# A change to a kernel

A Trainium2 kernel in raw Bass. Each change is traced through the code before it is run; then its result is given, and at the end why.

## The inputs

From the reference program:

~~~python
D_MODEL = 1024
BATCH = 1
SEQ = 1024
DEPTH = 1
DEC_BATCH = 8
DEC_SEQ = 8
PAST_LEN = 1024
PAGE_SIZE = 128
ATTN_GROUPS = ((128, 1), (512, 4), (2048, 16))
N_ATTN_GROUPS = len(ATTN_GROUPS)
HEADS_PER_GROUP = 8
HEAD_DIM = 64
A_WIDTH = HEADS_PER_GROUP * HEAD_DIM
ATTN_SCALE = HEAD_DIM ** -0.5
SSD_EXPAND = 2
D_INNER = SSD_EXPAND * D_MODEL
SSD_HEAD_DIM = 64
SSD_HEADS = D_INNER // SSD_HEAD_DIM
SSD_GROUPS = 4
SSD_HEADS_PER_GROUP = SSD_HEADS // SSD_GROUPS
SSD_STATE = 128
CONV_W = 4
CONV_DIM = D_INNER + 2 * SSD_GROUPS * SSD_STATE
SSD_CHUNK = 128
D_FF = ((8 * D_MODEL + 3 * 256 - 1) // (3 * 256)) * 256
N_IN = 3 * N_ATTN_GROUPS * A_WIDTH + D_INNER + CONV_DIM + SSD_HEADS + 2 * D_MODEL
RMS_EPS = 1e-6
kernel_name = 'hybrid_dilated_attn_ssd_step'
_drawn_inputs = setup_inputs
def setup_inputs(seed: int = 0) -> dict:
    key = jax.random.key(seed)
    ks = jax.random.split(key, 26)
    f32 = jnp.float32
    nrm = lambda k, shape, scale: jax.random.normal(k, shape, f32) * scale
    kv_shape = lambda w: (DEPTH, DEC_BATCH, min(w, PAST_LEN), 2, HEADS_PER_GROUP, HEAD_DIM)
    dt0 = jnp.exp(jax.random.uniform(ks[9], (DEPTH, SSD_HEADS), f32, np.log(1e-3), np.log(1e-1)))
    return {
        'x_prompt': nrm(ks[0], (BATCH, SEQ, D_MODEL), 1.0),
        'x_sample': nrm(ks[1], (DEC_BATCH, DEC_SEQ, D_MODEL), 1.0),
        'cache_kv_w128': nrm(ks[2], kv_shape(ATTN_GROUPS[0][0]), 1.0),
        'cache_kv_w512': nrm(ks[3], kv_shape(ATTN_GROUPS[1][0]), 1.0),
        'cache_kv_w2048': nrm(ks[4], kv_shape(ATTN_GROUPS[2][0]), 1.0),
        'state_conv': nrm(ks[5], (DEPTH, DEC_BATCH, CONV_W - 1, CONV_DIM), 1.0),
        'state_ssm': nrm(ks[6], (DEPTH, DEC_BATCH, SSD_HEADS, SSD_HEAD_DIM, SSD_STATE), 0.5),
        'pre_mix_norm': 1.0 + nrm(ks[7], (DEPTH, D_MODEL), 0.05),
        'w_in': nrm(ks[8], (DEPTH, D_MODEL, N_IN), D_MODEL ** -0.5),
        'conv_w': nrm(ks[10], (DEPTH, CONV_W, CONV_DIM), CONV_W ** -0.5),
        'conv_b': nrm(ks[11], (DEPTH, CONV_DIM), 0.02),
        'dt_bias': dt0 + jnp.log(-jnp.expm1(-dt0)),
        'a_log': jnp.log(jax.random.uniform(ks[12], (DEPTH, SSD_HEADS), f32, 1.0, 16.0)),
        'd_skip': 1.0 + nrm(ks[13], (DEPTH, SSD_HEADS), 0.1),
        'ssd_norm': 1.0 + nrm(ks[14], (DEPTH, D_INNER), 0.05),
        'w_attn_out': nrm(ks[15], (DEPTH, A_WIDTH, D_MODEL), A_WIDTH ** -0.5),
        'w_ssd_out': nrm(ks[16], (DEPTH, D_INNER, D_MODEL), D_INNER ** -0.5),
        'w_out': nrm(ks[17], (DEPTH, D_MODEL, D_MODEL), D_MODEL ** -0.5),
        'post_mix_norm': 1.0 + nrm(ks[18], (DEPTH, D_MODEL), 0.05),
        'pre_ffn_norm': 1.0 + nrm(ks[19], (DEPTH, D_MODEL), 0.05),
        'w_up': nrm(ks[20], (DEPTH, D_MODEL, 2 * D_FF), D_MODEL ** -0.5),
        'w_down': nrm(ks[21], (DEPTH, D_FF, D_MODEL), D_FF ** -0.5),
        'post_ffn_norm': 1.0 + nrm(ks[22], (DEPTH, D_MODEL), 0.05),
    }
def setup_inputs(seed=0):
    import zlib
    import numpy as np
    out = dict(_drawn_inputs(seed))
    spreads = {}
    factors = {}
    for name, (base, spread) in spreads.items():
        noise = np.random.default_rng([zlib.crc32(name.encode()), seed]).standard_normal(out[name].shape)
        drawn = base * np.exp(spread * noise) if base else spread * noise
        out[name] = jnp.asarray(drawn.astype(out[name].dtype))
    for name, factor in factors.items():
        out[name] = (out[name] * factor).astype(out[name].dtype)
    return out
~~~

## The kernel

This version passes the check below. Parts that the changes do not touch are left out, as marked.

~~~python
from contextlib import ExitStack
import concourse.bass as bass
from concourse import mybir
ACT = mybir.ActivationFunctionType
ALU = mybir.AluOpType
AX = mybir.AxisListType
F32 = mybir.dt.float32
F32R = mybir.dt.float32r
ds = bass.ds
P = 128
D = 1024
KD = D // P
# ... lines 13 to 15 left out
T = SEQ + NS
# ... lines 17 to 24 left out
NJ = AW // P
# ... lines 26 to 30 left out
XT = DI // SG // P
# ... lines 32 to 42 left out
TH = ((0, 368), (368, 736), (736, T))
# ... lines 44 to 50 left out
SSD_USES = 2 + 2 * XT + GT + 1 + KD
U_ATT = U_SSD + SG * SSD_USES
# ... lines 53 to 61 stand in the diff
C_SSD = 1
# ... lines 63 to 70 stand in the diff
          post_mix_norm, pre_ffn_norm, w_up, w_down, post_ffn_norm,
          y_prompt, y_sample, kvp0, kvp1, kvp2, conv_p, ssm_p, kvs0, kvs1, kvs2, conv_s, ssm_s):
    caches, kvp, kvs = (cache0, cache1, cache2), (kvp0, kvp1, kvp2), (kvs0, kvs1, kvs2)
    ctx = ExitStack()
    with ctx:
        def scratch(name, shape):
            return nc.dram_tensor(name, shape, F32, kind="Internal").ap()
        def sem(name):
            return ctx.enter_context(nc.semaphore(name))
        xt_scr = scratch("xt_scr", [P, KD, T])
        ba_scr = scratch("ba_scr", [P, KD, T])
# ... lines 82 to 85 left out
        gate_scr = scratch("gate_scr", [2, KD, P, T])
        o_scr = scratch("o_scr", [NJ, NG, SEQ, 132])
        mk_scr = scratch("mk_scr", [8, 1176])
        base = [1152]
        def at(name, shape, dt=F32, off=None):
            n = 4
            for s in shape[1:]:
                n *= s
            if off is None:
                off = base[0]
                base[0] += (n + 31) // 32 * 32
            return nc.alloc_sbuf_tensor_at(name, shape, dt, offset=off)
        H0 = base[0]
        hH = at("hH", [P, KD, T], F32R)
        hL = at("hL", [P, KD, T], F32R)
# ... lines 101 to 104 left out
        ones = at("ones", [P, P])
# ... lines 106 to 108 left out
        nrm = at("nrm", [P, 48])
        eps = at("eps", [P, 1])
# ... lines 111 to 117 left out
        R1 = base[0]
        base[0] += KD * T * 4
        X0 = base[0]
        base[0] += KD * T * 4
# ... lines 122 to 128 stand in the diff
            for nm, shape, dt in items:
                out.append(at(name + nm, shape, dt, off=o))
# ... lines 131 to 135 left out
        acc8 = at("acc8", [P, KD, T], off=X0)
        (xin,), _ = region(X1, "p0", [("xin", [P, NT, D], F32)])
        (xins, rows48, convrows, strows), _ = region(R1, "p0", [
            ("xins", [NS, D], F32), ("rows48", [48, P], F32), ("convrows", [5, CONVD], F32), ("strows", [24, CONVD], F32)])
        (dtsel, dv, de, du, dl, dr, dcum), o = region(X1, "dt", [
            ("sel", [SH, 16, P], F32)] + [(n, [SH, T], F32) for n in ("v", "e", "u", "l", "r", "c")])
        assert o <= T0
        (tokd, ccd), o = region(R1 + 4096, "dt", [("tok", [P, SG, 9, 4, HG], F32), ("cc", [P, CT, 29], F32)])
        hcol, rhsx = small[0:SH, 0:8], small[0:SH, 8:17]
# ... lines 145 to 150 stand in the diff
        yL = at("yL", [P, XT, T], F32R, off=X1)
        (bc,), o = region(R1, "ssd", [("bc", [P, 2, T], F32)])
# ... lines 153 to 184 left out
        aH = at("aH", [P, NJ, T], F32R, off=R1)
        aL = at("aL", [P, NJ, T], F32R, off=R1 + NJ * T * 4)
# ... lines 187 to 194 left out
        gates = [at("gate_a", [P, KD, T], off=H0), at("gate_b", [P, KD, T], off=H0 + KD * T * 4)]
        m2 = at("m2", [P, KD, T], off=R1)
        x1 = at("x1", [P, KD, T], off=X1)
        uH = [at(f"uH{i}", [P, 2, T], F32R, off=X0 + i * 4 * T * 4) for i in range(2)]
        uL = [at(f"uL{i}", [P, 2, T], F32R, off=X0 + i * 4 * T * 4 + 2 * T * 4) for i in range(2)]
        (yt, wrow, ncb, ncrow, yp0, yp1, yp2, fss), o = region(H0, "fin", [
            ("y", [P, NT + 1, D], F32), ("w", [P, D], F32), ("ncb", [P, CT, 27], F32), ("ncrow", [27, CONVD], F32),
            ("p0", [P, D], F32), ("p1", [P, D], F32), ("p2", [P, D], F32), ("ss", [P, NT + 1, 4], F32)])
        assert o <= H0 + 2 * KD * T * 4
# ... lines 204 to 209 stand in the diff
        TAIL = {**{n: [("x", n)] for n in range(9)}, 9: [("n", 0)], 10: [("f", 0)], 11: [("n", 1)], 12: [("f", 1)], 13: [("n", 2)],
                18: [("f", 2)], 20: [("f", 3)], 22: [("f", 4)], 23: [("f", t) for t in range(5, 9)]}
# ... lines 212 to 214 left out
        w_hi, w_split = sem("w_hi"), sem("w_split")
        g_ready = [sem(f"g_ready{c}") for c in range(3)]
        g_free = [sem(f"g_free{c}") for c in range(3)]
        x_in, par_in, col_in, consts, selfill = sem("x_in"), sem("par_in"), sem("col_in"), sem("consts"), sem("selfill")
        par_ps, par_out, xt_ps, xt_act, xt_dve = sem("par_ps"), sem("par_out"), sem("xt_ps"), sem("xt_act"), sem("xt_dve")
        sq_ready, sq_used, rs_ready = sem("sq_ready"), sem("sq_used"), sem("rs_ready")
        hv_ready, hH_ready, hL_ready = sem("hv_ready"), sem("hH_ready"), sem("hL_ready")
        scr_out = sem("scr_out")
        dt_act, dt_dve, dt_ps, dt_scr = sem("dt_act"), sem("dt_dve"), sem("dt_ps"), sem("dt_scr")
# ... lines 224 to 229 stand in the diff
            return (G if use % 2 == 0 else A)[c][0:rows, 0:TH[c][1] - TH[c][0]]
        def hv(k, c):
            w = TH[c][1] - TH[c][0]
            o = (k % 2) * TH[0][1]
            return sq[k % 4 // 2][:, o:o + w]
        def alone(eng):
            eng.sem_inc(pause, 1)
# ... lines 237 to 241 left out
        mg, mg_exp, mo_ready, mt_ready, aH_ready, aL_ready = sem("mg"), sem("mg_exp"), sem("mo_ready"), sem("mt_ready"), sem("aH_ready"), sem("aL_ready")
        kvn_ps, kvn_ev, kvn_out, mS_in = sem("kvn_ps"), sem("kvn_ev"), sem("kvn_out"), sem("mS_in")
        k_in, v_in, qb_ready, k_fill, kt_dve, kt_act, sc_done = (sem("k_in"), sem("v_in"), sem("qb_ready"), sem("k_fill"),
# ... lines 245 to 251 stand in the diff
        wrow_in, ncb_in, nct_out, yt_dve = sem("wrow_in"), sem("ncb_in"), sem("nct_out"), sem("yt_dve")
# ... lines 253 to 264 left out
        def blocks(gr, i):
# ... lines 266 to 268 left out
                return [i - 4, i]
# ... lines 270 to 276 stand in the diff
        cc_in, tok_in, nc_out = sem("cc_in"), sem("tok_in"), sem("nc_out")
# ... lines 278 to 293 left out
        assert all(sum(n for part in COPIES for g, _, n in part if g == gr) == ROWS[gr] - DS for gr in range(NG))
# ... lines 295 to 299 left out
        wao = w_attn_out[0].rearrange("(k p) n -> p k n", p=P)
        wou = w_out[0].rearrange("(k p) n -> p k n", p=P)
# ... lines 302 to 318 left out
        def stages():
# ... lines 320 to 326 stand in the diff
            yield C_FF + 4 + 60, 1, lambda i: down_chunks(FT // 2 - 1)
        block = ctx.enter_context(nc.Block())
        @block.sync
        def _(sp):
# ... lines 331 to 343 left out
            def load(n, src, kt, w, seq):
                if seq >= RAW - 1:
                    sp.wait_ge(w_split, n - RAW + 2)
                    if not isinstance(n, int):
                        alone(sp)
                sp.dma_start(wraw[seq % RAW][:, 0:kt * w].rearrange("p (k n) -> p k n", k=kt), src)\
                    .then_inc(raw_in[seq % RAW], 16)
            for s in unit_out:
                sp.sem_inc(s, 1)
# ... lines 353 to 401 left out
            def load_rest(dst, b, kv, s):
                sp.dma_start(dst[:, 1:5, :], caches[1][0, ds(b, 1), :, kv].rearrange("b (t p) h e -> p (b t) (h e)", p=P)).then_inc(s, 16)
                for t in range(4):
                    rows = caches[2][0, ds(b, 1), 256 * t:256 * t + 256, kv].rearrange("b (a i) h e -> (b a) i (h e)", i=16)
                    sp.dma_start(dst[:, 5 + t, :], rows[:, 0:DS, :]).then_inc(s, 16)
            for stage, (first, rounds, chunks) in enumerate(stages()):
                per = len(chunks(0))
                if stage == 2:
# ... lines 410 to 432 left out
                    sp.wait_ge(kvn_out, 16 * 6)
# ... lines 434 to 439 stand in the diff
                        load_k(b + 2)
# ... lines 441 to 468 stand in the diff
                    continue
                with sp.Fori(0, rounds) as i:
                    for k, (src, kt, w) in enumerate(chunks(i)):
                        load(i * per + (first + k), src, kt, w, first + k)
                        if stage == 1 and k >= 4:
                            copy_part(i * 2 + (k - 4) // 7, (k - 4) % 7)
                        if stage == 1 and k == 3:
# ... lines 476 to 483 left out
            for c in range(3):
                sp.wait_ge(g_ready[c], U_LAST - KD)
            sp.dma_start(ncb[:, :, :], nc_scr.rearrange("t p n -> p t n")).then_inc(ncb_in, 16)
            sp.dma_start(wrow[:, :], post_ffn_norm.partition_broadcast(P).rearrange("p a d -> p (a d)")).then_inc(wrow_in, 16)
            for t in range(NT + 1):
# ... lines 489 to 493 left out
                dst = y_prompt[0, t * P:(t + 1) * P, :] if t < NT else y_sample.rearrange("b s d -> (b s) d")
                sp.dma_start(dst, yt[0:r, t, :]).then_inc(y_out, 16)
            sp.wait_ge(copies, 16 * DB * sum(len(part) for part in COPIES))
# ... lines 497 to 501 left out
        def _(pool):
# ... lines 503 to 524 left out
            def split(n, u, kt, w, seq, guard=True):
                a, b, k = wraw[seq % RAW], seq % SPL, kt * w
                pool.wait_ge(raw_in[seq % RAW], raw_count(n, seq))
                if guard:
                    pool.wait_ge(g_ready[2], u)
                alone(pool)
                pool.tensor_copy(wH[b][:, 0:k], a[:, 0:k]).then_inc(w_hi, 1)
                pool.wait_ge(w_hi, n + 1)
                pool.tensor_tensor(wL[b][:, 0:k], a[:, 0:k], wH[b][:, 0:k].bitcast(F32), ALU.subtract).then_inc(w_split, 1)
# ... lines 534 to 558 left out
            SG_W = 2 + 2 * XT + GT
            with pool.Fori(0, SG) as g:
                for k in range(SSD_CH):
                    kt = KD if k < SG_W else XT
# ... lines 563 to 622 left out
                ins.then_inc(qb_ready, 1)
                pool.wait_ge(qb_ready, b + 1)
# ... lines 625 to 637 stand in the diff
            with pool.Fori(0, 5) as i:
                for t in range(12):
                    kt, w = (2, 512) if t % 6 >= 4 else (KD, P)
                    u = ends[t - 3] if t >= 3 else t - 2
                    split(i * 12 + (C_FF + 4 + t), i * 24 + (U_FF + 4 + u), kt, w, C_FF + 4 + t)
            for t in range(2):
                split(C_FF + 64 + t, U_FF + 124 - 8 + 4 * t, 2, 512, C_FF + 64 + t)
            for t in range(7):
                pool.wait_ge(job_act, JOBS.index(("x", t)) + 1)
                pool.wait_ge(fprod_done, t + 1)
                pool.tensor_tensor(yt[:, t, :], yt[:, t, :], yprod[t % 3][:, :], ALU.add).then_inc(yt_done, 1)
        @block.scalar
        def _(act):
            def evac(c, u, pieces):
                act.wait_ge(g_ready[c], u)
                for k, (dst, src) in enumerate(pieces):
                    ins = act.copy(dst, src)
                ins.then_inc(g_free[c], 1)
            def squares(src, n, base, used, before=None):
                for f in range(n):
                    if before:
                        before(f)
                    if f >= 2:
                        act.wait_ge(sq_used, used + f - 1)
                    act.activation(sq[f % 2][:, :], src[:, f, :], ACT.Square).then_inc(sq_ready, 1)
            def roots(n, u, before=None):
                for c in range(3):
                    if before:
                        before(c)
                    act.wait_ge(g_ready[c], u)
                    act.activation(cols(rs, c), gap(c), ACT.Sqrt, bias=eps[:, 0:1], scale=1.0 / (n * P))\
                       .then_inc(g_free[c], 1)
            def halves(base):
                k = 0
                for c in range(3):
                    for f in range(KD):
                        act.wait_ge(hv_ready, base + k + 1)
                        act.copy(cols(hH[:, f, :], c), hv(k, c)).then_inc(hH_ready, 1)
                        k += 1
# ... lines 677 to 715 left out
            with act.Fori(0, SG) as g:
                def conv_silu(m):
                    act.wait_ge(conv_dve, g * 18 + 3 * m + 3)
                    dst = conv_dst(m)
# ... lines 720 to 754 left out
                for m in range(6):
# ... lines 756 to 770 left out
                    act.activation(cacc[:, 0:CWID - 3], cr[:, 3:CWID], ACT.Identity,
                                   bias=ccg[:, m, 28:29], scale=ccg[:, m, 27:28]).then_inc(conv_act, 1)
# ... lines 773 to 840 left out
            def qkv_part(j, gr, i):
                k, c = i // 3, i % 3
                u = j * 9 + (U_ATT + gr * 3 + k + 1)
                dst = qkv[gr][k]
# ... lines 845 to 850 left out
            def unit(j, gr, nxt):
                n = j * 24 + 8 * gr
                for i in range(NT + 1):
                    if i < NT:
# ... lines 855 to 857 left out
                        kt = k_tile(gr, i)
# ... lines 859 to 864 left out
                        for s in range(2):
                            ins = act.activation(sbuf[i % 2][:, s, 0:w], sbuf[i % 2][:, s, 0:w], ACT.Exp, scale=-1.0,
                                                 bias=obuf[gr][:, i, 128 + s:129 + s], accum_out=obuf[gr][:, i, 130 + s:131 + s])
# ... lines 868 to 879 left out
            for j in range(NJ):
# ... lines 881 to 883 left out
                for i in range(2):
                    act.copy(aH[:, j, 512 * i:512 * i + 512], A[2 * (j % 2) + i][:, :]).then_inc(aH_ready, 1)
            for gr in range(NG):
# ... lines 887 to 889 left out
                for kv in range(2):
                    act.copy(kvn[:, kv, :], A[kv][0:NS, :]).then_inc(kvn_ev, 1)
            def keys_in(b):
                for j in range(NJ):
                    for i in (1, 2):
# ... lines 895 to 898 left out
                        act.copy(ktr[j % 2][:, lo:hi], A[(3 * j + i) % 4][:, 0:hi - lo]).then_inc(kt_act, 1)
            def expo(b):
                act.wait_ge(sm_dve, b * 3 + 1)
                act.activation(sS[:, :], sS[:, :], ACT.Exp, scale=-1.0, bias=nm3[:, 3:4], accum_out=sden[:, 0:1]).then_inc(sm_exp, 1)
            def probs_in(b):
                act.wait_ge(sp_ready, b + 1)
                act.copy(pts[:, 8, :], A[1][:, 0:NS])
                act.copy(pts[0:24, 9, :], A[1][0:24, NS:2 * NS]).then_inc(spt_act, 1)
# ... lines 907 to 911 left out
                expo(b + 1)
# ... lines 913 to 937 stand in the diff
                        act.activation(cols(sq[i], c), gff(c, 2 * i + 1), ACT.Silu).then_inc(g_free[c], 1)
                    for c in range(3):
                        act.wait_ge(g_free[c], u + 2 * i + 2)
                    act.copy(uH[par][:, i, :], sq[i][:, :]).then_inc(uH_ready, 1)
            k_even = [True]
# ... lines 943 to 949 stand in the diff
            for k, (kind, t) in enumerate(JOBS):
# ... lines 951 to 953 left out
                if kind == "x":
                    act.copy(yt[0:r, t, 0:512], b0[0:r, :])
                    act.copy(yt[0:r, t, 512:D], b1[0:r, :]).then_inc(job_act, 1)
                elif kind == "n":
                    act.copy(ncrow[:, D * t:D * t + 512], b0[0:27, :])
                    act.copy(ncrow[:, D * t + 512:D * t + D], b1[0:27, :]).then_inc(job_act, 1)
# ... lines 960 to 963 left out
                else:
# ... lines 965 to 968 left out
                    act.activation(junk[0:r, 512:D], b1[0:r, :], ACT.Square, accum_out=fss[0:r, t, 1:2]).then_inc(job_act, 1)
                    act.wait_ge(job_act, k + 1)
                    act.activation(fss[0:r, t, 2:3], fss[0:r, t, 1:2], ACT.Identity, bias=eps[0:r, 0:1], scale=1.0 / D).then_inc(fss_step, 1)
                    act.wait_ge(fss_step, 2 * t + 1)
                    act.activation(fss[0:r, t, 3:4], fss[0:r, t, 0:1], ACT.Sqrt, bias=fss[0:r, t, 2:3], scale=1.0 / D).then_inc(fss_step, 1)
        @block.vector
        def _(dve):
            def norm_halves(src, w, u, rbase, base):
                steps = [(c, f) for c in range(3) for f in range(KD)]
                def low(k):
                    c, f = steps[k]
                    dve.wait_ge(hH_ready, base + k + 1)
                    dve.tensor_tensor(cols(hL[:, f, :], c), hv(k, c), cols(hH[:, f, :], c).bitcast(F32),
                                      ALU.subtract).then_inc(hL_ready, 1)
                for k, (c, f) in enumerate(steps):
                    if f == 0:
                        dve.wait_ge(g_free[c], u)
                        dve.reciprocal(cols(rs, c), cols(rs, c)).then_inc(rs_ready, 1)
                        dve.wait_ge(rs_ready, rbase + c + 1)
                    dve.scalar_tensor_tensor(out=hv(k, c), in0=cols(src[:, f, :], c), scalar=nrm[:, w + f:w + f + 1],
                                             in1=cols(rs, c), op0=ALU.mult, op1=ALU.mult).then_inc(hv_ready, 1)
                    if k >= 1:
                        low(k - 1)
                low(len(steps) - 1)
# ... lines 993 to 1042 left out
            with dve.Fori(0, SG) as g:
# ... lines 1044 to 1174 left out
                def scale(c):
# ... lines 1176 to 1223 left out
            for j in range(NJ):
# ... lines 1225 to 1246 left out
                for i in range(2):
                    dve.wait_ge(aH_ready, 2 * j + i + 1)
                    part = slice(512 * i, 512 * i + 512)
# ... lines 1250 to 1256 left out
            def softmax(b):
# ... lines 1258 to 1260 left out
                for c, (lo, hi) in enumerate(((0, 152), (152, 664), (664, 1176))):
                    dve.wait_ge(g_ready[c], u)
                    alone(dve)
                    dve.tensor_tensor_reduce(sS[:, lo:hi], G[c][0:NS, 0:hi - lo], maskS[:, lo:hi], -ASC, 3e38,
                                             ALU.add, ALU.min, nm3[:, c:c + 1]).then_inc(g_free[c], 1)
                for c in range(3):
                    dve.wait_ge(g_free[c], u)
                dve.tensor_reduce(nm3[:, 3:4], nm3[:, 0:3], AX.X, ALU.min).then_inc(sm_dve, 1)
                dve.wait_ge(sm_exp, b + 1)
                dve.reciprocal(sden[:, 1:2], sden[:, 0:1]).then_inc(sm_dve, 1)
                dve.wait_ge(sm_dve, b * 3 + 2)
                dve.tensor_scalar(sS[:, :], sS[:, :], sden[:, 1:2], None, ALU.mult).then_inc(sm_dve, 1)
# ... lines 1273 to 1290 left out
            out_in(DB - 1)
# ... lines 1292 to 1323 stand in the diff
                    for c in range(3):
                        dve.wait_ge(g_free[c], u + 2 * i + 1)
                        dve.wait_ge(g_ready[c], u + 2 * i + 2)
                        dve.tensor_tensor(cols(sq[i], c), cols(sq[i], c), gff(c, 2 * i + 2), ALU.mult).then_inc(g_free[c], 1)
                    dve.wait_ge(uH_ready, k * 2 + i + 1)
                    dve.tensor_tensor(uL[par][:, i, :], sq[i][:, :], uH[par][:, i, :].bitcast(F32), ALU.subtract).then_inc(uL_ready, 1)
            def collect(u):
                for m in range(KD):
# ... lines 1332 to 1338 stand in the diff
                collect(i * 24 + (U_FF + 8))
                hidden(i * 2 + 2, 0, i * 24 + (U_FF + 16))
                collect(i * 24 + (U_FF + 20))
            def out_rows(t):
# ... lines 1343 to 1345 left out
                dve.reciprocal(fss[0:r, t, 2:3], fss[0:r, t, 3:4]).then_inc(frs_done, 1)
# ... lines 1347 to 1353 left out
            def out_add(t):
# ... lines 1355 to 1357 left out
                dve.tensor_tensor(yt[0:r, t, :], yt[0:r, t, :], yprod[t % 3][0:r, :], ALU.add).then_inc(yt_dve, 1)
            after = {12: 0, 14: 1, 20: 2, 22: 3}
            for n, (c, m) in enumerate(LAST):
                dve.wait_ge(g_ready[c], U_LAST + m + 1)
                dve.tensor_tensor(cols(m2[:, m, :], c), cols(m2[:, m, :], c), RING[n % 4][:, 0:TH[c][1] - TH[c][0]],
                                  ALU.add).then_inc(g_free[c], 1)
# ... lines 1364 to 1371 left out
        def _(pe):
            def bank(c, u):
                pe.wait_ge(g_free[c], u - 1)
            def product(c, u, slot, kt, w, m0, mw, mH, mL, first=False):
                if not first:
                    bank(c, u)
                into(gap(c, mw), c, slot, kt, w, m0, mw, mH, mL)
            def into(dst, c, slot, kt, w, m0, mw, mH, mL):
                last = None
                for k in range(kt):
                    hi = wH[slot][:, k * w + m0:k * w + m0 + mw]
                    lo = wL[slot][:, k * w + m0:k * w + m0 + mw]
                    pe.matmul(dst, hi, cols(mH[:, k, :], c), start=k == 0, stop=False)
                    pe.matmul(dst, hi, cols(mL[:, k, :], c), start=False, stop=False)
                    last = pe.matmul(dst, lo, cols(mH[:, k, :], c), start=False, stop=k == kt - 1)
                last.then_inc(g_ready[c], 1)
            def sums(n, u, base, first=False):
                for f in range(n):
                    pe.wait_ge(sq_ready, base + f + 1)
                    for c in range(3):
                        if f == 0 and not first:
                            bank(c, u)
                        mm = pe.matmul(gap(c), ones[:, :], cols(sq[f % 2], c), start=f == 0, stop=f == n - 1)
                        if f == n - 1:
                            mm.then_inc(g_ready[c], 1)
                        elif c == 2:
                            mm.then_inc(sq_used, 1)
# ... lines 1399 to 1612 left out
            def scores(b):
                first = isinstance(b, int)
# ... lines 1615 to 1675 left out
            pe.sem_inc(aS_out, 1)
            scores(0)
            with pe.Fori(0, DB - 1) as b:
                scores(b + 1)
# ... lines 1680 to 1703 stand in the diff
                pe.wait_ge(uL_ready, k * 2 + 4)
                for i in range(2):
                    pe.wait_ge(w_split, n + i + 2)
                    for m in range(4):
# ... lines 1708 to 1714 stand in the diff
                up(i * 12 + (C_FF + 10), i * 24 + (U_FF + 16), C_FF + 10)
                down(i * 12 + (C_FF + 14), i * 24 + (U_FF + 20), C_FF + 14, i * 2 + 1, 1)
            done = []
            def job(kind, t):
# ... lines 1719 to 1721 left out
                if k == 0:
                    for c in range(3):
                        pe.wait_ge(g_free[c], U_LAST)
# ... lines 1725 to 1733 left out
                else:
                    src = x1 if kind == "x" else m2
                    if kind == "f":
                        for c in range(3):
                            if TH[c][0] < t * P + r:
                                pe.wait_ge(g_free[c], U_LAST + KD)
# ... lines 1740 to 1744 left out
            for n, (c, m) in enumerate(LAST):
# ... lines 1746 to 1750 left out
                else:
                    cp, mp = LAST[n - 4]
# ... lines 1753 to 1778 left out
~~~

## The check

Each version is built for the chip and then run in the instruction-level simulator with its race detector on. The run must end, and the outputs must be finite and agree with the reference within bounds. A version can fail by a data race, a semaphore race, a deadlock, NaN or inf, wrong values, a read of memory that it has not written, or a refusal by the build. The simulator fills memory that was never written with NaN and refuses most reads of bytes that still belong to an earlier tile. The race detector takes semaphore waits and drains, with what follows from them, as order. Queue order serves between TensorE's matmuls and transposes, except in the row-tile case below; on another engine it does not order a compute instruction's write after an earlier compute instruction's read, whatever the distance. It also counts as data races, when nothing orders them, two engines on one PSUM bank and 32-partition quadrant, reads included; two matmuls from different row tiles of one tiling mode into one bank and quadrant; and two Pool instructions in which different Q7 cores both read or both write the same 16 partitions, the cores being counted from each operand's start partition. A wait on an engine's compute instruction covers its earlier compute instructions. Most reads of SBUF or PSUM bytes last written under another tensor's name are refused, padding included.

## Change 1, to the kernel above

~~~diff
--- before.py
+++ after.py
@@ -53,9 +53,7 @@
 U_SAM = U_ATT + NJ * NG * 3
 U_PROJ = U_SAM + DB
 U_OUT = U_PROJ + KD
-U_NORME = U_OUT + KD + 1
-U_NORMF = U_NORME + 1
-U_FF = U_NORMF
+U_FF = U_OUT + KD
 FF_USES = 4 + KD
 U_LAST = U_FF + (FT // 2 - 1) * FF_USES + 4
 C_DT = 0
@@ -63,8 +61,8 @@
 SSD_CH = 2 + 2 * XT + GT + KD // 2
 C_ATT = C_SSD + SG * SSD_CH
 C_PROJ = C_ATT + NJ * NG * 3
-C_OUT = C_PROJ + KD
-C_FF = C_OUT + KD
+C_OUT = C_PROJ + 3 * (KD // 2)
+C_FF = C_OUT + 3 * KD
 RAW, SPL = 2, 3
 def trunk(nc, x_prompt, x_sample, cache0, cache1, cache2, state_conv, state_ssm, pre_mix_norm, w_in,
           conv_w, conv_b, dt_bias, a_log, d_skip, ssd_norm, w_attn_out, w_ssd_out, w_out,
@@ -122,7 +120,7 @@
         X1 = base[0]
         base[0] += 2 * XT * T * 4
         T0 = base[0]
-        base[0] += 3 * T * 4
+        base[0] += 9 * TH[0][1] * 4
         assert base[0] <= nc.sbuf_usable_end, base[0]
         def region(start, name, items):
             out, o = [], start
@@ -145,6 +143,8 @@
         dskg, sng, eclg = small[:, 32:36], small[:, 36:40], small[:, 40:72].rearrange("p (a b) -> p a b", b=DB)
         sq = [at(f"sq{i}", [P, T], off=T0 + i * T * 4) for i in range(2)]
         rs = at("rs", [P, T], off=T0 + 2 * T * 4)
+        sE1, sqE0, sqE1, sqF0, sqF1, sE0, sF, hv0, hv1 = [at(f"mid{i}", [P, TH[0][1]], off=T0 + i * TH[0][1] * 4) for i in range(9)]
+        sE, sqE, sqF, hvb = [sE0, sE1], [sqE0, sqE1], [sqF0, sqF1], [hv0, hv1]
         xs = at("xs", [P, XT, T], off=X1)
         zs = at("zs", [P, XT, T], off=X1 + XT * T * 4)
         yH = at("yH", [P, XT, T], F32R, off=X1 + XT * T * 4)
@@ -204,6 +204,7 @@
         yprod = [yp0, yp1, yp2]
         ps = [ctx.enter_context(nc.psum_tensor(f"ps{i}", [P, 512], F32)) for i in range(8)]
         G, A = ps[0:3], ps[3:8]
+        RING6 = [G[0], G[1], G[2], A[0], A[1], A[2]]
         RING = [G[0], G[1], G[2], A[0]]
         PAIR = [(A[1], A[2]), (A[3], A[4])]
         LAST = [(c, m) for c in range(3) for m in range(KD)]
@@ -224,6 +225,8 @@
         pause = sem("pause")
         def gap(c, rows=P):
             return G[c][0:rows, 0:TH[c][1] - TH[c][0]]
+        def cols3(a, c):
+            return a[:, :, TH[c][0]:TH[c][1]]
         def cols(a, c):
             return a[:, TH[c][0]:TH[c][1]]
         def gff(c, use, rows=P):
@@ -245,7 +248,7 @@
                                                                 sem("kt_dve"), sem("kt_act"), sem("sc_done"))
         sm_dve, sm_exp, sp_ready, spt_dve, spt_act, spv_ready, aS_out = (sem("sm_dve"), sem("sm_exp"), sem("sp_ready"), sem("spt_dve"),
                                                                         sem("spt_act"), sem("spv_ready"), sem("aS_out"))
-        ba_in, xt_in, x1_done, facc_zero = sem("ba_in"), sem("xt_in"), sem("x1_done"), sem("facc_zero")
+        xt_in, x1_done, facc_zero = sem("xt_in"), sem("x1_done"), sem("facc_zero")
         v_done, uH_ready, uL_ready, add_done = sem("v_done"), sem("uH_ready"), sem("uL_ready"), sem("add_done")
         job_ready, job_act, fss_step, frs_done, fprod_done, yt_done, y_out = (
             sem("job_ready"), sem("job_act"), sem("fss_step"), sem("frs_done"), sem("fprod_done"), sem("yt_done"), sem("y_out"))
@@ -270,7 +273,9 @@
             return [i]
         def k_tile(gr, i):
             return {0: i - 7, 1: i - 4, 2: i}[gr] if i >= (7, 4, 0)[gr] else None
-        mix_in = [sem(f"mix_in{m}") for m in range(KD)]
+        gates_in, ba_in = sem("gates_in"), [sem(f"ba_in{c}") for c in range(3)]
+        essum_step, esum_ready, rsE_act, rsE_ready, x1_mul = sem("essum_step"), sem("esum_ready"), sem("rsE_act"), sem("rsE_ready"), sem("x1_mul")
+        sqF_ready, fssum_step, fsum_ready, rsF_act, rsF_ready = sem("sqF_ready"), sem("fssum_step"), sem("fsum_ready"), sem("rsF_act"), sem("rsF_ready")
         gate_out = [sem(f"gate_out{c}") for c in range(3)]
         mix_step = sem("mix_step")
         pad_ready, conv_act, conv_dve, conv_done = sem("pad_ready"), sem("conv_act"), sem("conv_dve"), sem("conv_done")
@@ -320,7 +325,6 @@
             yield C_DT, 1, lambda i: [(win[:, :, DT0:DT0 + SH], KD, SH)]
             yield C_SSD, SG, ssd_chunks
             yield C_ATT, NJ // 2, lambda i: att_chunks(2 * i) + att_chunks(2 * i + 1)
-            yield C_OUT, 1, lambda i: [(wou[:, :, m * P:(m + 1) * P], KD, P) for m in range(KD)]
             yield C_FF, 1, lambda i: up_chunks(0)
             yield C_FF + 4, 5, lambda i: (up_chunks(2 * i + 1) + down_chunks(2 * i)
                                           + up_chunks(2 * i + 2) + down_chunks(2 * i + 1))
@@ -434,6 +438,12 @@
                     load_v(0)
                     sp.wait_ge(k_fill, 12)
                     load_k(1)
+                    for c in range(3):
+                        sp.wait_ge(g_ready[c], U_SAM)
+                        sp.wait_ge(gate_out[c], 32 * KD + 1)
+                    for m in range(KD):
+                        for k in range(2):
+                            sp.dma_start(gates[k][:, m, :], gate_scr[k, m]).then_inc(gates_in, 16)
                     with sp.Fori(0, DB - 2) as b:
                         sp.wait_ge(k_fill, b * 12 + 24)
                         alone(sp)
@@ -441,28 +451,25 @@
                         sp.wait_ge(spv_ready, b + 1)
                         alone(sp)
                         load_v(b + 1)
-                    for m in range(2):
-                        load(C_PROJ + m, wao[:, :, m * P:(m + 1) * P], NJ, P, C_PROJ + m)
+                    def load_proj(n):
+                        m = n % (KD // 2)
+                        load(C_PROJ + n, wao[:, :, m * 2 * P:(m + 1) * 2 * P], NJ, 2 * P, C_PROJ + n)
+                    for n in range(2):
+                        load_proj(n)
                     sp.wait_ge(spv_ready, DB - 1)
                     load_v(DB - 1)
-                    for q in gate_out:
-                        sp.wait_ge(q, 32 * KD + 1)
-                    sp.wait_ge(g_ready[2], U_PROJ - 1)
-                    for m in range(2):
-                        for k in range(2):
-                            sp.dma_start(gates[k][:, m, :], gate_scr[k, m]).then_inc(mix_in[m], 16)
                     sp.wait_ge(spv_ready, DB)
-                    for m in range(KD):
-                        if m >= 2:
-                            for k in range(2):
-                                sp.dma_start(gates[k][:, m, :], gate_scr[k, m]).then_inc(mix_in[m], 16)
-                        sp.dma_start(acc8[:, m, :], ba_scr[:, m, :]).then_inc(mix_in[m], 16)
-                        if m + 2 < KD:
-                            load(C_PROJ + m + 2, wao[:, :, (m + 2) * P:(m + 3) * P], NJ, P, C_PROJ + m + 2)
+                    for c in range(3):
+                        sp.dma_start(cols3(acc8, c), cols3(ba_scr, c)).then_inc(ba_in[c], 16)
+                    for n in range(2, 3 * (KD // 2)):
+                        load_proj(n)
+                        if n == 5:
+                            sp.wait_ge(aL_ready, 2 * NJ + 1)
+                            sp.dma_start(x1[:, :, :], xt_scr).then_inc(xt_in, 16)
+                    for n in range(3 * KD):
+                        m = n % KD
+                        load(C_OUT + n, wou[:, :, m * P:(m + 1) * P], KD, P, C_OUT + n)
                     continue
-                if stage == 3:
-                    sp.wait_ge(aL_ready, 2 * NJ + 1)
-                    sp.dma_start(x1[:, :, :], xt_scr).then_inc(xt_in, 16)
                 if rounds == 1:
                     for k, (src, kt, w) in enumerate(chunks(0)):
                         load(first + k, src, kt, w, first + k)
@@ -625,13 +632,18 @@
             with pool.Fori(0, DB - 1) as b:
                 queries(b)
             queries(DB - 1)
-            for m in range(KD):
-                split(C_PROJ + m, U_PROJ + max(m - 2, -1), NJ, P, C_PROJ + m)
-            for m in range(KD):
-                split(C_OUT + m, U_OUT + m - 2, KD, P, C_OUT + m)
-            for t in range(3):
-                split(C_FF + t, U_OUT + 6 + t, KD, P, C_FF + t)
-            pool.wait_ge(x1_done, 2 * KD)
+            def last_use(n):
+                if n < C_PROJ:
+                    return 2, U_SAM
+                if n < C_OUT:
+                    return (n - C_PROJ) // 4, U_PROJ + 2 * ((n - C_PROJ) % 4) + 2
+                return (n - C_OUT) // KD, U_OUT + (n - C_OUT) % KD + 1
+            for n in range(C_PROJ, C_FF + 3):
+                c, u = last_use(n - SPL)
+                pool.wait_ge(g_ready[c], u)
+                kt, w = (NJ, 2 * P) if n < C_OUT else (KD, P)
+                split(n, 0, kt, w, n, guard=False)
+            pool.wait_ge(x1_done, 3 * KD)
             pool.memset(m2[:, :, :], 0.0).then_inc(facc_zero, 1)
             split(C_FF + 3, U_FF + 1, KD, P, C_FF + 3)
             ends = (1, 2, 3, 4, 8, 12, 13, 14, 15, 16, 20, 24)
@@ -913,25 +925,87 @@
             probs_in(DB - 1)
             act.wait_ge(aS_out, DB + 1)
             act.copy(aH[:, :, SEQ:T], aS[:, :, :]).then_inc(aH_ready, 1)
-            act.wait_ge(mix_step, 9 * KD)
+            def mixed_high(c):
+                for f in range(KD):
+                    act.wait_ge(mix_step, 3 * (c * KD + f + 1))
+                    act.copy(cols(hH[:, f, :], c), cols(acc8[:, f, :], c)).then_inc(hH_ready, 1)
+            def out_evict(c, m):
+                n, w = c * KD + m, TH[c][1] - TH[c][0]
+                src = RING6[n % 6][:, 0:w]
+                act.wait_ge(g_ready[c], U_OUT + m + 1)
+                act.copy(cols(m2[:, m, :], c), src)
+                if m == 0:
+                    dst = sE[c % 2]
+                else:
+                    dst = sqE[m % 2]
+                    if n >= 3:
+                        act.wait_ge(essum_step, (KD - 1) * c + max(m - 2, 0))
+                act.activation(dst[:, 0:w], src, ACT.Square).then_inc(g_free[c], 1)
+            def root_e(c):
+                w = TH[c][1] - TH[c][0]
+                act.wait_ge(esum_ready, c + 1)
+                act.activation(sE[c % 2][:, 0:w], A[3][:, 0:w], ACT.Sqrt, bias=eps[:, 0:1], scale=1.0 / D).then_inc(rsE_act, 1)
+            def x1_square(c, f):
+                w = TH[c][1] - TH[c][0]
+                act.wait_ge(x1_done, c * KD + f + 1)
+                if f >= 3:
+                    act.wait_ge(fssum_step, (KD - 1) * c + f - 2)
+                dst = sqF[f % 2] if f else sF
+                act.activation(dst[:, 0:w], cols(x1[:, f, :], c), ACT.Square).then_inc(sqF_ready, 1)
+            def root_f(c):
+                w = TH[c][1] - TH[c][0]
+                act.wait_ge(fsum_ready, c + 1)
+                act.activation(sF[:, 0:w], A[4][:, 0:w], ACT.Sqrt, bias=eps[:, 0:1], scale=1.0 / D).then_inc(rsF_act, 1)
+            def h2_high(c, f):
+                w = TH[c][1] - TH[c][0]
+                act.wait_ge(hv_ready, 3 * KD + c * KD + f + 1)
+                act.copy(cols(hH[:, f, :], c), hvb[f % 2][:, 0:w]).then_inc(hH_ready, 1)
             for c in range(3):
-                for f in range(KD):
-                    act.copy(cols(hH[:, f, :], c), cols(acc8[:, f, :], c)).then_inc(hH_ready, 1)
+                mixed_high(c)
             for m in range(KD):
-                for c in range(3):
-                    evac(c, U_OUT + m + 1, [(cols(m2[:, m, :], c), gap(c))])
-            for c in range(3):
-                act.wait_ge(g_free[c], U_OUT + KD)
-            squares(m2, KD, 8, 7)
-            roots(KD, U_NORME)
-            squares(x1, KD, 16, 14, lambda f: act.wait_ge(x1_done, 2 * f + 2))
-            roots(KD, U_NORMF)
-            halves(3 * KD)
-            act.wait_ge(hL_ready, 72)
-            def hidden(k, u):
+                out_evict(0, m)
+            for c in range(2):
+                root_e(c)
+                out_evict(c + 1, 0)
+                for f in range(0, 2):
+                    x1_square(c, f)
+                out_evict(c + 1, 1)
+                for f in range(2, 5):
+                    x1_square(c, f)
+                out_evict(c + 1, 2)
+                for f in range(5, 8):
+                    x1_square(c, f)
+                out_evict(c + 1, 3)
+                out_evict(c + 1, 4)
+                root_f(c)
+                for f in range(0, 2):
+                    h2_high(c, f)
+                out_evict(c + 1, 5)
+                for f in range(2, 5):
+                    h2_high(c, f)
+                out_evict(c + 1, 6)
+                for f in range(5, 8):
+                    h2_high(c, f)
+                out_evict(c + 1, 7)
+            def silu_first(c):
+                act.wait_ge(g_ready[c], U_FF + 1)
+                act.activation(cols(sq[0], c), gff(c, 1), ACT.Silu).then_inc(g_free[c], 1)
+            root_e(2)
+            act.wait_ge(uL_ready, 1)
+            for f in range(0, 4):
+                x1_square(2, f)
+            silu_first(0)
+            for f in range(4, 8):
+                x1_square(2, f)
+            silu_first(1)
+            root_f(2)
+            for f in range(8):
+                h2_high(2, f)
+            silu_first(2)
+            def hidden(k, u, first=False):
                 par = k_par(k)
                 for i in range(2):
-                    for c in range(3):
+                    for c in (() if first and i == 0 else range(3)):
                         act.wait_ge(uL_ready, k * 2 + i + 1)
                         act.wait_ge(g_ready[c], u + 2 * i + 1)
                         act.wait_ge(g_free[c], u + 2 * i)
@@ -943,7 +1017,7 @@
             def k_par(k):
                 k_even[0] = not k_even[0]
                 return 1 if k_even[0] else 0
-            hidden(0, U_FF)
+            hidden(0, U_FF, first=True)
             with act.Fori(0, 5) as i:
                 hidden(i * 2 + 1, i * 24 + (U_FF + 4))
                 hidden(i * 2 + 2, i * 24 + (U_FF + 16))
@@ -1292,32 +1366,109 @@
             dve.wait_ge(aH_ready, 9)
             dve.wait_ge(aS_out, DB + 1)
             dve.tensor_tensor(aL[:, :, SEQ:T], aS[:, :, :], aH[:, :, SEQ:T].bitcast(F32), ALU.subtract).then_inc(aL_ready, 1)
-            for m in range(KD):
-                dve.wait_ge(mix_in[m], 48)
-                for c in range(3):
-                    part, ga, n = cols(acc8[:, m, :], c), cols(gates[0][:, m, :], c), 9 * m + 3 * c
+            def mix(c):
+                dve.wait_ge(ba_in[c], 16)
+                for m in range(KD):
+                    n = c * KD + m
+                    part, ga = cols(acc8[:, m, :], c), cols(gates[0][:, m, :], c)
                     dve.tensor_tensor(part, part, cols(gates[1][:, m, :], c), ALU.mult).then_inc(mix_step, 1)
                     dve.wait_ge(g_ready[c], U_PROJ + m + 1)
-                    dve.tensor_tensor(ga, ga, gap(c), ALU.mult).then_inc(g_free[c], 1)
+                    dve.tensor_tensor(ga, ga, RING6[n % 6][:, 0:TH[c][1] - TH[c][0]], ALU.mult).then_inc(g_free[c], 1)
                     dve.wait_ge(g_free[c], U_PROJ + m + 1)
-                    dve.wait_ge(mix_step, n + 1)
+                    dve.wait_ge(mix_step, 3 * n + 1)
                     dve.tensor_tensor(part, part, ga, ALU.add).then_inc(mix_step, 2)
-            for k, (c, f) in enumerate([(c, f) for c in range(3) for f in range(KD)]):
-                dve.wait_ge(hH_ready, 24 + k + 1)
-                dve.tensor_tensor(cols(hL[:, f, :], c), cols(acc8[:, f, :], c), cols(hH[:, f, :], c).bitcast(F32),
+            def mixed_low(c):
+                for f in range(KD):
+                    dve.wait_ge(hH_ready, 24 + c * KD + f + 1)
+                    dve.tensor_tensor(cols(hL[:, f, :], c), cols(acc8[:, f, :], c), cols(hH[:, f, :], c).bitcast(F32),
+                                      ALU.subtract).then_inc(hL_ready, 1)
+            def out_square(c, m):
+                n, w = c * (KD - 1) + m - 1, TH[c][1] - TH[c][0]
+                dve.wait_ge(g_free[c], U_OUT + m + 1)
+                if n:
+                    dve.wait_ge(essum_step, n)
+                dve.tensor_tensor(sE[c % 2][:, 0:w], sE[c % 2][:, 0:w], sqE[m % 2][:, 0:w], ALU.add).then_inc(essum_step, 1)
+            def factor_e(c):
+                w = TH[c][1] - TH[c][0]
+                dve.wait_ge(rsE_act, c + 1)
+                dve.reciprocal(sE[c % 2][:, 0:w], sE[c % 2][:, 0:w]).then_inc(rsE_ready, 1)
+                dve.wait_ge(rsE_ready, c + 1)
+            def x1_scale(c, f):
+                w = TH[c][1] - TH[c][0]
+                part = cols(m2[:, f, :], c)
+                dve.scalar_tensor_tensor(out=part, in0=part, scalar=nrm[:, 8 + f:9 + f], in1=sE[c % 2][:, 0:w],
+                                         op0=ALU.mult, op1=ALU.mult).then_inc(x1_mul, 1)
+            def x1_add(c, f):
+                part = cols(x1[:, f, :], c)
+                dve.wait_ge(x1_mul, c * KD + f + 1)
+                dve.tensor_tensor(part, part, cols(m2[:, f, :], c), ALU.add).then_inc(x1_done, 1)
+            def x1_rows(c, f0, f1):
+                x1_scale(c, f0)
+                for f in range(f0, f1):
+                    if f + 1 < f1:
+                        x1_scale(c, f + 1)
+                    x1_add(c, f)
+            def x1_squares(c):
+                w = TH[c][1] - TH[c][0]
+                for f in range(1, KD):
+                    n = c * (KD - 1) + f - 1
+                    dve.wait_ge(sqF_ready, c * KD + f + 1)
+                    if n:
+                        dve.wait_ge(fssum_step, n)
+                    dve.tensor_tensor(sF[:, 0:w], sF[:, 0:w], sqF[f % 2][:, 0:w], ALU.add).then_inc(fssum_step, 1)
+            def factor_f(c):
+                w = TH[c][1] - TH[c][0]
+                dve.wait_ge(rsF_act, c + 1)
+                dve.reciprocal(sF[:, 0:w], sF[:, 0:w]).then_inc(rsF_ready, 1)
+                dve.wait_ge(rsF_ready, c + 1)
+            def h2_low(c, f):
+                w = TH[c][1] - TH[c][0]
+                dve.wait_ge(hH_ready, 48 + c * KD + f + 1)
+                dve.tensor_tensor(cols(hL[:, f, :], c), hvb[f % 2][:, 0:w], cols(hH[:, f, :], c).bitcast(F32),
                                   ALU.subtract).then_inc(hL_ready, 1)
+            def h2_rows(c, f0, f1):
+                w = TH[c][1] - TH[c][0]
+                for f in range(f0, f1):
+                    if f >= 2:
+                        dve.wait_ge(hL_ready, 48 + c * KD + f - 1)
+                    dve.scalar_tensor_tensor(out=hvb[f % 2][:, 0:w], in0=cols(x1[:, f, :], c), scalar=nrm[:, 16 + f:17 + f],
+                                             in1=sF[:, 0:w], op0=ALU.mult, op1=ALU.mult).then_inc(hv_ready, 1)
+                    if f:
+                        h2_low(c, f - 1)
+                if f1 == KD:
+                    h2_low(c, KD - 1)
+            dve.wait_ge(gates_in, 16 * 2 * KD)
+            mix(0)
+            mixed_low(0)
+            mix(1)
+            mix(2)
+            mixed_low(1)
+            mixed_low(2)
+            for m in range(1, KD):
+                out_square(0, m)
             dve.wait_ge(xt_in, 16)
-            for c in range(3):
-                dve.wait_ge(g_free[c], U_NORME)
-                dve.reciprocal(cols(rs, c), cols(rs, c)).then_inc(rs_ready, 1)
-            dve.wait_ge(rs_ready, 18)
-            for f in range(KD):
-                dve.scalar_tensor_tensor(out=m2[:, f, :], in0=m2[:, f, :], scalar=nrm[:, 8 + f:9 + f], in1=rs[:, :],
-                                         op0=ALU.mult, op1=ALU.mult).then_inc(x1_done, 1)
-                dve.wait_ge(x1_done, 2 * f + 1)
-                dve.tensor_tensor(x1[:, f, :], x1[:, f, :], m2[:, f, :], ALU.add).then_inc(x1_done, 1)
-            dve.wait_ge(x1_done, 2 * KD)
-            norm_halves(x1, 16, U_NORMF, 18, 48)
+            for c in range(2):
+                factor_e(c)
+                x1_rows(c, 0, 4)
+                out_square(c + 1, 1)
+                x1_rows(c, 4, 8)
+                out_square(c + 1, 2)
+                x1_squares(c)
+                out_square(c + 1, 3)
+                factor_f(c)
+                h2_rows(c, 0, 3)
+                out_square(c + 1, 4)
+                h2_rows(c, 3, 6)
+                out_square(c + 1, 5)
+                h2_rows(c, 6, 8)
+                out_square(c + 1, 6)
+                out_square(c + 1, 7)
+            dve.sem_inc(uL_ready, 2)
+            factor_e(2)
+            x1_rows(2, 0, 8)
+            x1_squares(2)
+            factor_f(2)
+            h2_rows(2, 0, 8)
             dve.wait_ge(facc_zero, 1)
             def hidden(k, par, u):
                 for i in range(2):
@@ -1332,7 +1483,6 @@
                     for c in range(3):
                         dve.wait_ge(g_ready[c], u + m + 1)
                         dve.tensor_tensor(cols(m2[:, m, :], c), cols(m2[:, m, :], c), gff(c, m + 1), ALU.add).then_inc(g_free[c], 1)
-            dve.sem_inc(uL_ready, 2)
             hidden(0, 0, U_FF)
             with dve.Fori(0, 5) as i:
                 hidden(i * 2 + 1, 1, i * 24 + (U_FF + 4))
@@ -1680,24 +1830,71 @@
                 values(b)
             values(DB - 1)
             pe.wait_ge(aL_ready, 2 * NJ + 1)
-            for m in range(KD):
-                pe.wait_ge(w_split, C_PROJ + m + 2)
-                for c in range(3):
-                    product(c, U_PROJ + m + 1, (C_PROJ + m) % SPL, NJ, P, 0, P, aH, aL)
-            for m in range(KD):
-                pe.wait_ge(w_split, C_OUT + m + 2)
-                for c in range(3):
-                    if m == 0:
-                        pe.wait_ge(hL_ready, 24 + KD * (c + 1))
-                    product(c, U_OUT + m + 1, (C_OUT + m) % SPL, KD, P, 0, P, hH, hL)
-            sums(KD, U_NORME, 8)
-            sums(KD, U_NORMF, 16)
-            def up(n, u, n0, first=False):
+            for c in range(3):
+                pe.wait_ge(g_free[c], U_PROJ)
+            for c in range(3):
+                for m in range(KD):
+                    n, k = c * KD + m, C_PROJ + c * (KD // 2) + m // 2
+                    if m % 2 == 0:
+                        pe.wait_ge(w_split, k + 2)
+                    if n >= 6:
+                        cp, mp = LAST[n - 6]
+                        pe.wait_ge(g_free[cp], U_PROJ + mp + 1)
+                    into(RING6[n % 6][:, 0:TH[c][1] - TH[c][0]], c, k % SPL, NJ, 2 * P, m % 2 * P, P, aH, aL)
+            def out_product(c, m):
+                n, k = c * KD + m, C_OUT + c * KD + m
+                pe.wait_ge(w_split, k + 2)
+                if m == 0:
+                    pe.wait_ge(hL_ready, 24 + KD * (c + 1))
+                cp, mp = LAST[n - 6]
+                pe.wait_ge(g_free[cp], (U_OUT if n >= 6 else U_PROJ) + mp + 1)
+                into(RING6[n % 6][:, 0:TH[c][1] - TH[c][0]], c, k % SPL, KD, P, 0, P, hH, hL)
+            def e_sums(c):
+                w = TH[c][1] - TH[c][0]
+                pe.wait_ge(essum_step, (KD - 1) * (c + 1))
+                if c:
+                    pe.wait_ge(rsE_act, c)
+                pe.matmul(A[3][:, 0:w], ones[:, :], sE[c % 2][:, 0:w], start=True, stop=True).then_inc(esum_ready, 1)
+            def f_sums(c):
+                w = TH[c][1] - TH[c][0]
+                pe.wait_ge(fssum_step, (KD - 1) * (c + 1))
+                if c:
+                    pe.wait_ge(rsF_act, c)
+                pe.matmul(A[4][:, 0:w], ones[:, :], sF[:, 0:w], start=True, stop=True).then_inc(fsum_ready, 1)
+            for c in range(3):
+                for m in range(KD):
+                    out_product(c, m)
+                    if c and m == 0:
+                        e_sums(c - 1)
+                    if c and m == 4:
+                        f_sums(c - 1)
+            def up_part(i, c):
+                pe.wait_ge(g_free[c], U_FF + i - 1)
+                into(gff(c, i + 1), c, (C_FF + i) % SPL, KD, P, 0, P, hH, hL)
+            pe.wait_ge(hL_ready, 48 + 2 * KD)
+            for c in range(3):
+                pe.wait_ge(g_free[2], U_OUT + 6 + c)
+            pe.wait_ge(w_split, C_FF + 2)
+            up_part(0, 0)
+            e_sums(2)
+            up_part(0, 1)
+            pe.wait_ge(w_split, C_FF + 3)
+            up_part(1, 0)
+            up_part(1, 1)
+            pe.wait_ge(w_split, C_FF + 4)
+            up_part(2, 0)
+            f_sums(2)
+            up_part(2, 1)
+            pe.wait_ge(hL_ready, 48 + 3 * KD)
+            for i in range(3):
+                up_part(i, 2)
+            pe.wait_ge(w_split, C_FF + 5)
+            for c in range(3):
+                up_part(3, c)
+            def up(n, u, n0):
                 for i in range(4):
                     pe.wait_ge(w_split, n + i + 2)
                     for c in range(3):
-                        if first and i == 0:
-                            pe.wait_ge(hL_ready, 48 + KD * (c + 1))
                         pe.wait_ge(g_free[c], u + i - 1)
                         into(gff(c, i + 1), c, (n0 + i) % SPL, KD, P, 0, P, hH, hL)
             def down(n, u, n0, k, par):
@@ -1708,7 +1905,6 @@
                         for c in range(3):
                             pe.wait_ge(g_free[c], u + 4 * i + m - 1)
                             into(gff(c, m + 1), c, (n0 + i) % SPL, 2, 512, m * P, P, uH[par], uL[par])
-            up(C_FF, U_FF, C_FF, first=True)
             with pe.Fori(0, 5) as i:
                 up(i * 12 + (C_FF + 4), i * 24 + (U_FF + 4), C_FF + 4)
                 down(i * 12 + (C_FF + 8), i * 24 + (U_FF + 8), C_FF + 8, i * 2, 0)
~~~

### Trace

1. Hunks in order.
- Constants: U_NORME and U_NORMF go, U_FF = U_OUT + 8, C_OUT = C_PROJ + 12, C_FF = C_OUT + 24.
- SBUF: the T0 area grows from 13056 to 13248 bytes. Nine `mid` tensors of 1472 bytes alias sq0, sq1 and rs.
- PSUM: RING6 = G0, G1, G2, A0, A1, A2. A[3] and A[4] take the two norm sums.
- Semaphores: mix_in goes; gates_in, ba_in[3], the essum/esum/rsE set, x1_mul, and the sqF/fssum/fsum/rsF set come in.
- SP: the gates load after U_SAM, wao is loaded in 12 double-width chunks, and wou in 24 chunks. x1 is loaded at n == 5.
- Pool: a `last_use` loop covers the splits, then a wait for x1_done 24.
- ACT: mixed_high, out_evict, root_e, x1_square, root_f, h2_high and silu_first are interleaved.
- DVE: mix, mixed_low, out_square, x1_rows, x1_squares and h2_rows are interleaved.
- PE: the products run c-major on RING6, with e_sums, f_sums and up_part.

2. Space and aliases. Growth is 192 bytes; the total cannot be formed because the allocations are partly left out. Byte ranges from T0: sE1 0–1472, sqE0 to 2944, sqE1 to 4416, sqF0 to 5888, sqF1 to 7360, sE0 to 8832, sF to 10304, hv0 to 11776, hv1 to 13248. Does silu_first(0), writing sq[0] bytes 0–1472, hit a live sE1? It follows `root_e(2)`, whose esum_ready 3 needs essum_step 21. The last reads of sE1, sqE0 and sqE1 all precede that, so the aliases hold once that point is reached.

3. Gates at H0. `sp.wait_ge(g_ready[c], U_SAM)` puts the load after the attention products that read hH and hL. Whether a sample buffer also lies at H0 is in left-out lines, so that stays open. In mix, n = 0 gives the mult +1, a wait for mix_step 1, then the add +2. Mixed_high(0) f = 0 waits for 3, which only that add can complete: the next mult alone brings the count to at most 2 before it. The last trip, n = 23, waits for 70 and ends at 72. Since hH[:, f] at c has the bytes of gates[0][:, f] at c, the wait for 3*(n+1) closes the overwrite.

4. Ring and slots. Projection n = 6 takes G0 again and waits for g_free[0] at U_PROJ + 1. Out n = 0 takes LAST[-6] = (2, 2), projection index 18, bank 18 % 6 = 0, which matches. Weight chunk C_PROJ + 3 waits for g_ready[0] at U_PROJ + 2, the last use of chunk C_PROJ (m = 0, 1). C_FF + 2 waits for g_ready[2] at U_OUT + 8, the last use of C_FF - 1. Each chunk is 1024 elements, 4 × 256 or 8 × 128. The slots are sound.

5. Start of the output stage. Out_product(0,0) waits for hL_ready 32 and for g_free[2] at U_PROJ + 3. DVE runs mix(0), mixed_low(0), mix(1), mix(2), while ACT runs mixed_high for all three, so these progress. ACT then runs out_evict(0, 0..7), and DVE out_square(0, 1..7) brings essum_step to 7. For m = 3 ACT waits for essum_step 1, given by out_square(0,1), which needs only g_free[0] at U_OUT + 2. No knot here.

6. The interleaved loop, c = 0, ACT side. Does each wait have a producer that does not itself sit behind ACT? The printed order is:
- root_e(0)
- out_evict(1,0), bringing g_free[1] to U_OUT + 1
- x1_square(0,0), x1_square(0,1)
- out_evict(1,1), bringing g_free[1] to U_OUT + 2
- x1_square(0,2), (0,3), (0,4)
- out_evict(1,2), which would bring g_free[1] to U_OUT + 3

E_sums(0) comes after out_product(1,0), and the ring frees that bank by earlier evictions, so root_e(0) is reached and passes.

7. The same trip, DVE side:
- factor_e(0)
- x1_rows(0,0,4), bringing x1_done to 4
- out_square(1,1), waiting for g_free[1] at U_OUT + 2
- x1_rows(0,4,8), bringing x1_done to 8
- out_square(1,2), waiting for g_free[1] at U_OUT + 3
- x1_squares(0), the first instructions to increment fssum_step

Out_square(1,1) is met by out_evict(1,1), because x1_square(0,0) and (0,1) need only x1_done 1 and 2, and out_evict(1,1) needs only essum_step 7.

8. The guard in x1_square is `if f >= 3: act.wait_ge(fssum_step, (KD - 1) * c + f - 2)`. For c = 0, f = 2 there is no such wait. For f = 3 the value is 1. Fssum_step is incremented only in x1_squares, and x1_squares(0) stands behind out_square(1,2) on DVE. Out_square(1,2) opens with `dve.wait_ge(g_free[c], U_OUT + m + 1)`, here g_free[1] ≥ U_OUT + 3.

9. Can anything else bring g_free[1] to U_OUT + 3? Mix ends it at U_PROJ + 8 = U_OUT, since mix waits for `U_PROJ + m + 1` after each of its own increments. Out_evict adds one per m, and the third is out_evict(1,2), issued on ACT after x1_square(0,4). Silu_first(1) comes far later on ACT. PE does not increment g_free. So ACT at x1_square(0,3) waits for DVE's x1_squares(0), while DVE at out_square(1,2) waits for ACT's out_evict(1,2). Neither engine can step over its own wait.

10. Is the cycle dependent on timing? Both orders are written by hand in raw code, and an engine's waits are taken in its stream order, so it closes on every schedule. PE cannot help: it can run ahead only until the RING6 banks fill, then waits for evictions. Pool waits for chunk uses or for x1_done 24. The same knot would recur for c = 1, at fssum_step 8.

11. Remaining places. Out_evict(c, m) and its essum_step waits keep sqE two deep: for m = 3 the value 7c + 1 is the read of m = 1. Sums banks A[3] and A[4] are outside RING6 and outside gff's A[0..2]. Up_part(0,0) takes A[0], last used by out n = 21 and freed by g_free[2] at U_OUT + 6, which is waited for. DVE's instructions here have SBUF inputs or one PSUM input, which is legal. Nothing earlier than the loop shows a certain fault.

12. Weighing. The possible H0 overlap in unseen lines is unproven. The ACT/DVE cycle in the first trip is certain from printed lines. The forecast is that the run stops with ACT waiting for fssum_step 1 and DVE for g_free[1] at U_OUT + 3: a deadlock.

Verdict before the run: it deadlocks (chance of passing: 3 in 100).

### Result

The version deadlocked.

~~~text
DeadlockException: Deadlock detected!
simulate(): machine quiescent with 10 timeline(s) still parked — deadlock:
  Core 0: DVE waits for ACT, ACT waits for DVE.
  The program has branches, so an instruction said to be still to come may never run.
  Core 0: DVE is stuck at I-5986 (EventSemaphore, just before kernel.py:1390): g_free1 (Sem108) is 148 and must be >= 149. ACT I-3798 (Activation, kernel.py:943) would add 1, but comes 4 instructions after I-3791, where ACT is stuck; 41 more instructions would add to it.
  Core 0: ACT is stuck at I-3791 (Activation, kernel.py:954): fssum_step (Sem202) is 0 and must be >= 1. DVE I-5989 (TensorTensor, kernel.py:1418) would add 1, but comes 2 instructions after I-5986, where DVE is stuck; 20 more instructions would add to it.
  Core 0: SP is stuck at I-1013 (DMACopy, kernel.py:353): w_split (Sem103) is 138 and must be >= 139. PL I-2000 (TensorTensor, kernel.py:540) would add 1, but comes 2 instructions after I-1997, where PL is stuck; 25 more instructions would add to it.
  Core 0: PE is stuck at I-12217 (Matmult, kernel.py:1863): fssum_step (Sem202) is 0 and must be >= 7. DVE I-5989 (TensorTensor, kernel.py:1418) would add 1, but comes 2 instructions after I-5986, where DVE is stuck; 20 more instructions would add to it.
  Core 0: PL is stuck at I-1997 (EventSemaphore, just before kernel.py:538): g_ready1 (Sem105) is 151 and must be >= 152. PE I-12243 (Matmult, kernel.py:1536) would add 1, but comes 25 instructions after I-12217, where PE is stuc
~~~

## Trying a fix

Steps 7 to 10 found this cycle: ACT's line has fssum_step at 0 of 1, DVE's has g_free1 at 148 of 149. `x1_squares(c)` stood one call too late on DVE. Moving it before `out_square(c + 1, 2)` mends both trips and keeps every guard.

~~~diff
--- before.py
+++ after.py
@@ -1453,6 +1453,6 @@
                 out_square(c + 1, 1)
                 x1_rows(c, 4, 8)
+                x1_squares(c)
                 out_square(c + 1, 2)
-                x1_squares(c)
                 out_square(c + 1, 3)
                 factor_f(c)
~~~

ACT's x1_square(0, 3) and (0, 4) are now fed before DVE needs out_evict(1, 2). That eviction needs only essum_step 7, and out_evict(1, 3) needs 8, which out_square(1, 1) already gave. Out_evict(1, 4) needs 9, given by the moved out_square(1, 2). The later calls and the c = 1 trip also close when traced. No space or count changes. The risk left is a fault hidden behind the deadlock, likely in overlaps with left-out buffers. Chance of passing: 80 in 100.

The patched version passed the check.

The run confirms that the moved call removes the deadlock; the patched version was not run on a chip. It cures the fault: the guards stay and only DVE's order changes. On DVE `out_square(c + 1, 2)` now stands behind seven square sums. The forecast's "needs only essum_step 7" is false: `out_evict(1, 2)` also waits for `g_ready[1]` at U_OUT + 3. By the printed lines, moving ACT's `out_evict(c + 1, 2)` before `x1_square(c, 3)` would also break the cycle (not run).

## Why change 1 failed

The rule: a wait is safe only if its producer does not itself stand behind something that the waiting engine issues later. Here it comes from the two-buffer ring `sqF`, which ACT fills and DVE empties, crossed with evictions that DVE waits for.

Before the change ACT evicted all of m2 before it squared x1, and `squares` waited for `sq_used`, which PE's `sums` gave. No DVE sum of squares stood between.

By the code, the waits are explicit and each engine takes its stream in order, so a chip would hang as well (not run).

The trace in hindsight. The forecast was right. Steps 8 and 9 decided it, on the call orders listed in steps 6 and 7.

Step 10 is false in "it can run ahead only until the RING6 banks fill, then waits for evictions". PE stops in `f_sums(0)`, after `out_product(1, 4)`, at fssum_step 7. The ring would have stopped it only at out n = 16, because n = 9 is the last eviction.

Step 7 is false in "out_evict(1,1) needs only essum_step 7". It also waits for `g_ready[1]` at U_OUT + 2, which PE supplies.

Step 3 left the H0 overlap open on left-out lines. The patched version has the same gate load and passed, which settles it for the simulator only.

To carry over. When two engines' hand-interleaved streams wait on each other, list both streams side by side. For each wait, check that its producer does not stand behind a wait that the waiting engine meets only later in its own stream.
